# Feed-forward block product (seven-product Strassen-Winograd scheme): new order of weight chunks and products, swapped token halves, fused operand preparation, and new PSUM placement around the first block quad

A Trainium2 kernel in Tile, reviewed for correctness before it was run.

## The reference

~~~python
import math
import jax, jax.numpy as jnp
from jax import lax
import numpy as np
D_MODEL = 1024
BATCH = 1
SEQ = 512
DEPTH = 2
HEAD_DIM = 64
CONV_CH = 256
CONV_K = 31
SC_CH = 256
SC_K = 3
SWA_Q_HEADS = 4
SWA_KV_HEADS = 2
WINDOW = 128
BLOCK = 128
FOX_HEADS = 4
N_BUCKETS = 32
MAX_DISTANCE = 128
D_FF = 2816
N_BRANCH = 4
EPS = 1e-6
NEG_INF = -1e30
SWA_COLS = (SWA_Q_HEADS + 2 * SWA_KV_HEADS) * HEAD_DIM
FOX_COLS = 3 * FOX_HEADS * HEAD_DIM + FOX_HEADS
_SIZES = (CONV_CH, CONV_CH,
          SC_CH, SC_CH, SC_CH,
          SWA_Q_HEADS * HEAD_DIM, SWA_KV_HEADS * HEAD_DIM, SWA_KV_HEADS * HEAD_DIM,
          FOX_HEADS * HEAD_DIM, FOX_HEADS * HEAD_DIM, FOX_HEADS * HEAD_DIM, FOX_HEADS,
          N_BRANCH * D_MODEL)
SPLITS = tuple(int(s) for s in np.cumsum(_SIZES)[:-1])
IN_COLS = int(sum(_SIZES))
kernel_name = "hybrid_gated_conformer_shortconv_swa_fox"
def _rmsnorm(x, g):
    xf = x.astype(jnp.float32)
    y = xf * lax.rsqrt(jnp.mean(xf * xf, axis=-1, keepdims=True) + EPS)
    return (y * g.astype(jnp.float32)).astype(x.dtype)
def _layernorm(x, g, b):
    xf = x.astype(jnp.float32)
    mu = jnp.mean(xf, axis=-1, keepdims=True)
    var = jnp.mean(jnp.square(xf - mu), axis=-1, keepdims=True)
    y = (xf - mu) * lax.rsqrt(var + EPS)
    return (y * g.astype(jnp.float32) + b.astype(jnp.float32)).astype(x.dtype)
def _swiglu(x, w_gate, w_up, w_down):
    return (jax.nn.silu(x @ w_gate) * (x @ w_up)) @ w_down
def _causal_depthwise_conv(x, w):
    k = w.shape[0]
    return lax.conv_general_dilated(
        x, w[:, None, :].astype(x.dtype), window_strides=(1,), padding=[(k - 1, 0)],
        dimension_numbers=("NWC", "WIO", "NWC"), feature_group_count=x.shape[-1])
def _t5_bucket(dist):
    max_exact = N_BUCKETS // 2
    d = jnp.maximum(dist, 1).astype(jnp.float32)
    large = max_exact + (jnp.log(d / max_exact) / math.log(MAX_DISTANCE / max_exact)
                         * (N_BUCKETS - max_exact)).astype(jnp.int32)
    large = jnp.minimum(large, N_BUCKETS - 1)
    return jnp.where(dist < max_exact, dist, large)
def _sliding_window_attention(q, k, v, sink, rel_bias):
    b, t, hq, dh = q.shape
    hkv = k.shape[2]
    grp = hq // hkv
    nb = t // BLOCK
    qb = q.reshape(b, nb, BLOCK, hkv, grp, dh)
    kb = k.reshape(b, nb, BLOCK, hkv, dh)
    vb = v.reshape(b, nb, BLOCK, hkv, dh)
    pad = ((0, 0), (1, 0), (0, 0), (0, 0), (0, 0))
    kk = jnp.concatenate([jnp.pad(kb, pad)[:, :-1], kb], axis=2)
    vv = jnp.concatenate([jnp.pad(vb, pad)[:, :-1], vb], axis=2)
    s = jnp.einsum("bnqhgd,bnkhd->bnhgqk", qb, kk,
                   preferred_element_type=jnp.float32) * (dh ** -0.5)
    qi = jnp.arange(BLOCK)[:, None] + BLOCK
    ki = jnp.arange(2 * BLOCK)[None, :]
    dist = qi - ki
    local_ok = (dist >= 0) & (dist < WINDOW)
    blk_ok = (jnp.arange(nb)[:, None, None] > 0) | (ki[None] >= BLOCK)
    mask = local_ok[None] & blk_ok
    bias = rel_bias[_t5_bucket(jnp.maximum(dist, 0))]
    bias = bias.transpose(2, 0, 1).reshape(hkv, grp, BLOCK, 2 * BLOCK).astype(jnp.float32)
    s = jnp.where(mask[None, :, None, None], s + bias, NEG_INF)
    sk = sink.astype(jnp.float32).reshape(hkv, grp)[:, :, None, None]
    m = jnp.maximum(jnp.max(s, axis=-1, keepdims=True), sk)
    p = jnp.exp(s - m)
    p = p / (jnp.sum(p, axis=-1, keepdims=True) + jnp.exp(sk - m))
    o = jnp.einsum("bnhgqk,bnkhd->bnqhgd", p.astype(v.dtype), vv)
    return o.reshape(b, t, hq * dh)
def _forgetting_attention(q, k, v, log_f):
    b, t, h, dh = q.shape
    nb = t // BLOCK
    cum = jnp.cumsum(log_f, axis=1)
    cum_k = cum.transpose(0, 2, 1)
    qb = q.reshape(b, nb, BLOCK, h, dh).transpose(1, 0, 2, 3, 4)
    cq = cum.reshape(b, nb, BLOCK, h).transpose(1, 0, 3, 2)
    kpos = jnp.arange(t)
    def one_block(args):
        q_blk, c_blk, bi = args
        s = jnp.einsum("bqhd,bkhd->bhqk", q_blk, k,
                       preferred_element_type=jnp.float32) * (dh ** -0.5)
        s = s + (c_blk[..., :, None] - cum_k[:, :, None, :])
        qpos = bi * BLOCK + jnp.arange(BLOCK)
        s = jnp.where(kpos[None, :] <= qpos[:, None], s, NEG_INF)
        p = jax.nn.softmax(s, axis=-1)
        return jnp.einsum("bhqk,bkhd->bqhd", p.astype(v.dtype), v)
    o = lax.map(one_block, (qb, cq, jnp.arange(nb)))
    return o.transpose(1, 0, 2, 3, 4).reshape(b, t, h * dh)
def _normal(k, shape, scale):
    return scale * jax.random.normal(k, shape, jnp.float32)
def setup_inputs(seed: int = 0) -> dict:
    key = jax.random.key(seed)
    ks = jax.random.split(key, 32)
    L, D = DEPTH, D_MODEL
    return {
        "x": _normal(ks[0], (BATCH, SEQ, D), 1.0),
        "rel_bias": _normal(ks[1], (N_BUCKETS, SWA_Q_HEADS), 0.5),
        "ffn1_norm": 1.0 + _normal(ks[2], (L, D), 0.05),
        "ffn1_w_gate": _normal(ks[3], (L, D, D_FF), D ** -0.5),
        "ffn1_w_up": _normal(ks[4], (L, D, D_FF), D ** -0.5),
        "ffn1_w_down": _normal(ks[5], (L, D_FF, D), D_FF ** -0.5),
        "mix_norm": 1.0 + _normal(ks[6], (L, D), 0.05),
        "w_in": _normal(ks[7], (L, D, IN_COLS), D ** -0.5),
        "b_forget": 3.0 + _normal(ks[8], (L, FOX_HEADS), 0.5),
        "conf_dw": _normal(ks[9], (L, CONV_K, CONV_CH), CONV_K ** -0.5),
        "conf_dw_b": _normal(ks[10], (L, CONV_CH), 0.02),
        "conf_ln_g": 1.0 + _normal(ks[11], (L, CONV_CH), 0.05),
        "conf_ln_b": _normal(ks[12], (L, CONV_CH), 0.02),
        "conf_w_out": _normal(ks[13], (L, CONV_CH, D), CONV_CH ** -0.5),
        "sc_conv": _normal(ks[14], (L, SC_K, SC_CH), SC_K ** -0.5),
        "sc_w_out": _normal(ks[15], (L, SC_CH, D), SC_CH ** -0.5),
        "swa_q_norm": 1.0 + _normal(ks[16], (L, HEAD_DIM), 0.05),
        "swa_k_norm": 1.0 + _normal(ks[17], (L, HEAD_DIM), 0.05),
        "swa_sink": _normal(ks[18], (L, SWA_Q_HEADS), 0.5),
        "swa_w_o": _normal(ks[19], (L, SWA_Q_HEADS * HEAD_DIM, D), (SWA_Q_HEADS * HEAD_DIM) ** -0.5),
        "fox_q_norm": 1.0 + _normal(ks[20], (L, HEAD_DIM), 0.05),
        "fox_k_norm": 1.0 + _normal(ks[21], (L, HEAD_DIM), 0.05),
        "fox_w_o": _normal(ks[22], (L, FOX_HEADS * HEAD_DIM, D), (FOX_HEADS * HEAD_DIM) ** -0.5),
        "w_out": _normal(ks[23], (L, D, D), D ** -0.5),
        "ffn2_norm": 1.0 + _normal(ks[24], (L, D), 0.05),
        "ffn2_w_gate": _normal(ks[25], (L, D, D_FF), D ** -0.5),
        "ffn2_w_up": _normal(ks[26], (L, D, D_FF), D ** -0.5),
        "ffn2_w_down": _normal(ks[27], (L, D_FF, D), D_FF ** -0.5),
    }
def reference(x, rel_bias, ffn1_norm, ffn1_w_gate, ffn1_w_up, ffn1_w_down, mix_norm, w_in,
              b_forget, conf_dw, conf_dw_b, conf_ln_g, conf_ln_b, conf_w_out, sc_conv, sc_w_out,
              swa_q_norm, swa_k_norm, swa_sink, swa_w_o, fox_q_norm, fox_k_norm, fox_w_o, w_out,
              ffn2_norm, ffn2_w_gate, ffn2_w_up, ffn2_w_down):
    bsz, t = x.shape[0], x.shape[1]
    for l in range(DEPTH):
        x = x + 0.5 * _swiglu(_rmsnorm(x, ffn1_norm[l]), ffn1_w_gate[l], ffn1_w_up[l], ffn1_w_down[l])
        h = _rmsnorm(x, mix_norm[l])
        z = h @ w_in[l]
        (c_a, c_b, s_b, s_c, s_x, a_q, a_k, a_v,
         f_q, f_k, f_v, f_f, z_gate) = jnp.split(z, SPLITS, axis=-1)
        u = c_a * jax.nn.sigmoid(c_b)
        u = _causal_depthwise_conv(u, conf_dw[l]) + conf_dw_b[l]
        u = jax.nn.silu(_layernorm(u, conf_ln_g[l], conf_ln_b[l]))
        p_conf = u @ conf_w_out[l]
        p_sc = (s_b * _causal_depthwise_conv(s_c * s_x, sc_conv[l])) @ sc_w_out[l]
        q = _rmsnorm(a_q.reshape(bsz, t, SWA_Q_HEADS, HEAD_DIM), swa_q_norm[l])
        k = _rmsnorm(a_k.reshape(bsz, t, SWA_KV_HEADS, HEAD_DIM), swa_k_norm[l])
        v = a_v.reshape(bsz, t, SWA_KV_HEADS, HEAD_DIM)
        p_swa = _sliding_window_attention(q, k, v, swa_sink[l], rel_bias) @ swa_w_o[l]
        q2 = _rmsnorm(f_q.reshape(bsz, t, FOX_HEADS, HEAD_DIM), fox_q_norm[l])
        k2 = _rmsnorm(f_k.reshape(bsz, t, FOX_HEADS, HEAD_DIM), fox_k_norm[l])
        v2 = f_v.reshape(bsz, t, FOX_HEADS, HEAD_DIM)
        log_f = jax.nn.log_sigmoid(f_f.astype(jnp.float32) + b_forget[l].astype(jnp.float32))
        p_fox = _forgetting_attention(q2, k2, v2, log_f) @ fox_w_o[l]
        g = jax.nn.sigmoid(z_gate).reshape(bsz, t, N_BRANCH, D_MODEL)
        merged = (g[:, :, 0] * p_conf + g[:, :, 1] * p_sc
                  + g[:, :, 2] * p_swa + g[:, :, 3] * p_fox)
        x = x + merged @ w_out[l]
        x = x + 0.5 * _swiglu(_rmsnorm(x, ffn2_norm[l]), ffn2_w_gate[l], ffn2_w_up[l], ffn2_w_down[l])
    return x
_drawn_inputs = setup_inputs
def setup_inputs(seed=0):
    import zlib
    import numpy as np
    out = dict(_drawn_inputs(seed))
    spreads = {}
    factors = {'conf_dw_b': 3.4,
     'conf_ln_b': 7.088,
     'swa_q_norm': 8.0,
     'swa_k_norm': 8.0,
     'swa_sink': 29.626,
     'fox_q_norm': 6.609,
     'fox_k_norm': 5.872}
    for name, (base, spread) in spreads.items():
        noise = np.random.default_rng([zlib.crc32(name.encode()), seed]).standard_normal(out[name].shape)
        drawn = base * np.exp(spread * noise) if base else spread * noise
        out[name] = __import__('jax').numpy.asarray(drawn.astype(out[name].dtype))
    for name, factor in factors.items():
        out[name] = (out[name] * factor).astype(out[name].dtype)
    return out
~~~

## The kernel before

This version passed the check below.

Parts that the change does not touch are left out, as marked.

~~~python
from collections import deque
from contextlib import ExitStack
import numpy as np
import concourse.bass as bass
from concourse import mybir
F32 = mybir.dt.float32
F32R = mybir.dt.float32r
BF16 = mybir.dt.bfloat16
I32 = mybir.dt.int32
AF = mybir.ActivationFunctionType
ALU = mybir.AluOpType
AX = mybir.AxisListType
P = 128
S = 512
NB = 4
D = 1024
KD = 8
FF = 2816
NF = 22
SEGS = ((0, 8), (8, 16), (16, 22))
PAD = 24
NSTD = 4
B11, B21, B22, T1, T3, T2, T4 = range(0, 1792, 256)
EPS = 1e-6
NEG = -1e30
O_N1, O_NM, O_N2 = 0, 8, 16
O_DW = 24
O_DWB = O_DW + 62
O_LNG = O_DWB + 2
O_LNB = O_LNG + 2
O_SC = O_LNB + 2
O_AQ = O_SC + 6
O_AK, O_FQ, O_FK = O_AQ + 1, O_AQ + 2, O_AQ + 3
O_SK = O_AK + 3
O_BF = O_SK + 4
NPAR = O_BF + 4
C_ONE = 0
C_ID = 128
C_TRI = 256
C_CM = 512
C_1 = 640
C_OH = 641
C_NEG = C_OH + 384
C_J = C_NEG + 384
NCST = C_J + P
SWA_PAIRS = ((0, 2), (1, 3))
NMM = 4
ZORDER = ("ca0", "cb0", "ca1", "cb1", "sc0", "A", "sx0", "sb0", "V", "sc1", "F", "sx1", "sb1")
GROUPS = {"A": 384, "V": 388, "F": 512}
NMM = 4
def _trunk(tc, xin, wst, wa, wv, wf, par, relb, cst, out):
    nc = tc.nc
    ctx = ExitStack()
    odd = ctx.enter_context(tc.tile_pool(name="odd", bufs=1))
    odd.tile([P, PAD], F32, tag="pad", name="pad")
    sb = ctx.enter_context(tc.tile_pool(name="sb", bufs=1))
    psp = ctx.enter_context(tc.tile_pool(name="ps", bufs=1, space=bass.MemoryType.PSUM))
    uid = [0]
    stage = {}
    def T(shape, dt, tag, bufs=1, pool=None):
        uid[0] += 1
        n = int(np.prod(shape[1:])) * (2 if dt == BF16 else 4)
        pool = stage[pool] if pool else odd if n % 2048 else sb
        return pool.tile(shape, dt, tag=tag, bufs=bufs, name=f"{tag}_{uid[0]}")
    def open_stage(*names):
        cx = ExitStack()
        for n in names:
            uid[0] += 1
            stage[n] = cx.enter_context(tc.tile_pool(name=f"{n}{uid[0]}", bufs=1))
        return cx
    def PSM():
        uid[0] += 1
        return psp.tile([P, S], F32, tag="mm", bufs=NMM, name=f"mm_{uid[0]}")
    def PSB():
        uid[0] += 1
        return psp.tile([P, S], F32, tag="bg", bufs=8 - NMM, name=f"bg_{uid[0]}")
    def TP():
        return T([P, S], F32, "tp", 4)
    def SP():
        return T([P, S], F32, "sp", 3)
    def SM(n):
        return T([P, n], F32, f"sm{n}", 6)
    def LT(i, dt=F32R):
        return T([P, S], dt, f"L{i}", pool=None if i in (24, 28) else "mix")
    def f(ap):
        return ap.bitcast(F32)
    active, waiting, small = [], deque(), deque()
    def step(g):
        try:
            next(g)
            return True
        except StopIteration:
            return False
# ... lines 94 to 104 left out
    V, A = nc.vector, nc.scalar
    mm = nc.tensor.matmul
    unit = [None]
    after_unit = mybir.DependencyInfo(mybir.DependencyClass.Sync, mybir.DependencyReason.DATA)
    def stt(o, i0, s, i1, a, b):
        return V.scalar_tensor_tensor(out=o, in0=i0, scalar=s, in1=i1, op0=a, op1=b)
    def ts(o, i0, s1, s2, a, b=None):
        if b is None:
            V.tensor_scalar(out=o, in0=i0, scalar1=s1, scalar2=None, op0=a)
        else:
            V.tensor_scalar(out=o, in0=i0, scalar1=s1, scalar2=s2, op0=a, op1=b)
    x = [T([P, S], F32, f"x{k}") for k in range(KD)]
    pt_ = T([P, 2 * NPAR], F32, "par")
    ct = T([P, C_OH], F32, "cst")
    nc.sync.dma_start(pt_, par)
    ones = ct[:, C_ONE:C_ONE + P]
    one = ct[:, C_1:C_1 + 1]
    ident = ct[:, C_ID:C_ID + P]
    tri = ct[:, C_TRI:C_TRI + 2 * P]
    def pc(l, o, n=1):
        return pt_[:, l * NPAR + o:l * NPAR + o + n]
    wg = {"A": wa, "V": wv, "F": wf}
    nchunk = wst.shape[0]
    RW, RX = ("ws0", "ws1"), tuple(f"X{i}" for i in range(5))
    HW, LW, HE, LE = ("h0", "h1", "h2"), ("l0", "l1", "l2"), ("h3", "h4"), ("l3",)
    items = []
    ci = 0
    def item(kind, n, srcs, q=False, raw=RW, a1=None, turn=0):
        items.append((kind, n, srcs, raw, q, a1 or (4 if q else 2), 3 if q else 2, turn))
    def chunk(kind="w", k=1, **kw):
        nonlocal ci
        item(kind, 1024, [wst[ci + i] for i in range(k)], **kw)
        ci += k
    def ffn_items():
        for _ in range(2 * NSTD):
            chunk()
        f0, nq, q = len(items), (NF - NSTD) // 2, 0
        both = RW + RX
        chunk("A11", q=True)
        for t0, t1 in SEGS:
            for t in range(max(t0, NSTD), t1, 2):
                kw = dict(q=True, raw=both, turn=f0)
                if q:
                    chunk("A12", **kw)
                else:
                    chunk("A12", q=True)
                chunk("S2", 2, a1=None if q else 2, **kw)
                item("S3", 1024, [], **kw)
                item("S1", 1024, [], **kw)
                q += 1
                if q < nq:
                    chunk("A11", **kw)
                else:
                    chunk(**kw)
                item("S4", 1024, [], **kw)
                if q == nq:
                    chunk(**kw)
                item("A22", 1024, [], **kw)
            for _ in range(t1 - t0 if t1 < NF else t1 - t0 - 2):
                if t1 < NF:
                    chunk(**kw)
                else:
                    chunk()
    for l in range(2):
        ffn_items()
        kc = {z: 4 * l for z in GROUPS}
        for z in ZORDER:
            if z in GROUPS:
                for _ in range(4):
                    item("w", 2 * GROUPS[z], [wg[z][kc[z]]])
                    kc[z] += 1
            else:
                chunk()
        for _ in range(4 * (2 + 8) + 8):
            chunk()
        ffn_items()
    assert ci == nchunk
    used, seq = {}, [0]
    def place(names):
        n = min(names, key=lambda m: used.get(m, 0))
        seq[0] += 1
        used[n] = seq[0]
        return n
    raws, heads, ready = {}, {}, {}
    pr, p1, p2, turn = [0], [0], [0], [0]
    blk = {}
    def wtile(names, dt):
        n = place(names)
        if n in HE + LE:
            return T([P, 1024], dt, n, pool="ffn")
        return T([P, 1024], dt, *((n,) if n in RX else (n[:-1], 2 if n in RW else 3)))
    def load_raw(i):
        kind, n, srcs, raw = items[i][:4]
        raws[i] = []
        for src in srcs:
            t = wtile(raw, F32)[:, 0:n]
            nc.sync.dma_start(t, src)
            raws[i].append(t)
        pr[0] = i + 1
    def make_head(i):
        kind, n, _, _, q = items[i][:5]
        while pr[0] <= i:
            load_raw(pr[0])
        r = raws.pop(i)
        if kind == "S2":
            blk["A21"], blk["A22"] = r
            s1, s2 = T([P, 1024], F32, "X5"), T([P, 1024], F32, "X6")
            V.tensor_add(s1, *r)
            V.tensor_add(s2, s1, blk["A11"])
            blk["S1"], blk["S2"], src = s1, s2, s2
        elif kind == "S3":
            src = T([P, 1024], F32, "X7")
            V.tensor_add(src, blk["A11"], blk["A21"])
        elif kind == "S4":
            src = blk["S2"]
            V.tensor_add(src, src, blk["A12"])
        elif r:
            blk[kind] = src = r[0]
        else:
            src = blk[kind]
        hi = wtile(HW + HE if q else HW, F32R)[:, 0:n]
        A.copy(hi, src)
        heads[i] = (src, hi)
        p1[0] = i + 1
    def make_rest(i):
        src, hi = heads.pop(i)
        lo = wtile(LW + LE if items[i][4] else LW, F32R)[:, 0:items[i][1]]
        V.tensor_sub(lo, src, f(hi))
        ready[i] = (hi, lo)
        p2[0] = i + 1
    def nextw():
        n = turn[0]
        while True:
            i, j = p1[0], p2[0]
            if i < len(items) and i <= n + items[i][5] and i - j < 2:
                make_head(i)
                while pr[0] < len(items) and pr[0] <= i + 3 and items[pr[0]][7] and items[pr[0]][7] <= n:
                    load_raw(pr[0])
            elif j < i and j <= n + items[j][6]:
                make_rest(j)
            else:
                break
        turn[0] += 1
        return ready.pop(n)
    def load_first():
        ts_ = []
# ... lines 251 to 262 left out
        for h in range(2):
            sl = slice(512 * h, 512 * h + 512)
            for t in ts_:
                split(t[1][:, sl], t[2][:, sl], t[0][:, sl])
            for k in (1, 2, 3) if h == 0 else (4, 5, 6, 7):
                norm_split(st, k)
# ... lines 269 to 273 left out
    def mm3(ps, w, xx, first, last):
        mm(ps, lhsT=w[0], rhs=xx[0], start=first, stop=False)
        mm(ps, lhsT=w[0], rhs=xx[1], start=False, stop=False)
        unit[0] = mm(ps, lhsT=w[1], rhs=xx[0], start=False, stop=last)
    def split(o_hi, o_lo, src):
        A.copy(o_hi, src)
        V.tensor_sub(o_lo, src, f(o_hi))
    def rsq(v, n):
        r, t = SM(n), SM(n)
        ri = r.bitcast(I32)
        ts(ri, v.bitcast(I32), 1, None, ALU.logical_shift_right)
        ts(ri, ri, -1, 0x5F3759DF, ALU.mult, ALU.add)
        for _ in range(3):
            stt(t, r, -0.5, r, ALU.mult, ALU.mult)
            V.tensor_mul(t, t, v)
            stt(r, t, 1.5, r, ALU.add, ALU.mult)
        return r
    def row_factor(src, scale, eps, res):
        ps = PSB()
        for j in range(NB):
            mm(ps[:, j:j + 1], lhsT=src[:, j * P:(j + 1) * P], rhs=one, start=True, stop=True)
        v = SM(NB)
        ts(v, ps[:, 0:NB], scale, eps, ALU.mult, ALU.add)
        r = rsq(v, NB)
        yield
        ps = PSB()
        for j in range(NB):
            nc.tensor.transpose(ps[:, j * P:(j + 1) * P], r[:, j:j + 1].to_broadcast([P, P]), ident)
        A.copy(res, ps)
    class Norm:
        pass
# ... lines 305 to 313 left out
    def norm_split(st, k):
        g = pc(st.l, st.off + k)
        hi, lo = xpair(st, k)
        A.activation(hi, x[k], AF.Identity, scale=g)
        stt(lo, x[k], g, f(hi), ALU.mult, ALU.subtract)
        st.x.append((hi, lo))
        norm_sq(st, k)
# ... lines 321 to 332 left out
    def renorm(st):
        st.x = []
        for k in range(KD):
            y = TP()
            hi, lo = xpair(st, k)
            stt(y, x[k], pc(st.l, st.off + k), st.rb, ALU.mult, ALU.mult)
            split(hi, lo, y)
            st.x.append((hi, lo))
    def proj(st, w, ps):
        for k in range(KD):
            mm3(ps, (w[0][:, k, :], w[1][:, k, :]), st.x[k], k == 0, k == KD - 1)
    def proj2(st, wa, pa, wb, pb, ticks=(4, 6)):
        for k in range(KD):
            for w, ps in ((wa, pa), (wb, pb)):
                mm3(ps, (w[0][:, k, :], w[1][:, k, :]), st.x[k], k == 0, k == KD - 1)
            if k in ticks:
                tick()
    def down(hs, mg, nk, after):
        pss = [PSM() for _ in range(4)]
        for kc in range(nk):
            w = kt(nextw(), S)
            for c in range(4):
                for kk in range(2):
                    mm3(pss[c], (w[0][:, kk, c * P:(c + 1) * P], w[1][:, kk, c * P:(c + 1) * P]),
                        hs[2 * kc + kk], kc == 0 and kk == 0, kc == nk - 1 and kk == 1)
                if kc == nk - 1:
                    after(4 * mg + c, pss[c])
            yield
    def ffn(st, nxt, fin=None, first=False):
        cx = open_stage("ffn", "tf")
        T([P, 16], F32, "off", pool="tf")
        th, tl = ([T([P, 1808], F32R, f"{n}{k}", pool="tf") for k in range(4)] for n in ("th", "tl"))
        def halves(k):
            y = T([P, 2 * S], F32, "cc", 2, pool="ffn")
            ta, tb = SP(), SP()
            for i in range(2):
                stt(y[:, S * i:S * i + S], x[k + 4 * i], pc(st.l, st.off + k + 4 * i), st.rb, ALU.mult, ALU.mult)
            b = [y[:, 256 * i:256 * i + 256] for i in range(4)]
            split(th[k][:, B11:B11 + 256], tl[k][:, B11:B11 + 256], b[0])
            V.tensor_sub(ta[:, 0:256], b[0], b[1])
            V.tensor_sub(ta[:, 256:S], b[1], b[3])
            A.copy(th[k][:, B21:B21 + S], y[:, S:2 * S])
            A.copy(th[k][:, T1:T1 + S], ta)
            stt(tb[:, 0:256], ta[:, 0:256], -1.0, b[3], ALU.mult, ALU.subtract)
            V.tensor_add(tb[:, 256:S], b[2], tb[:, 0:256])
            A.copy(th[k][:, T2:T2 + S], tb)
            for o, src in ((B21, y[:, S:2 * S]), (T1, ta), (T2, tb)):
                V.tensor_sub(tl[k][:, o:o + S], src, f(th[k][:, o:o + S]))
        def product(ps, w, o, first=False):
            for s in range(2):
                for k in range(4):
                    c = slice(256 * k + P * s, 256 * k + P * s + P)
                    d, t0, t1 = ps[:, 256 * s:256 * s + 256], th[k][:, o:o + 256], tl[k][:, o:o + 256]
                    mm(d, lhsT=w[0][:, c], rhs=t0, start=first and s == 0 and k == 0, stop=False,
                       skip_group_check=True)
                    mm(d, lhsT=w[0][:, c], rhs=t1, start=False, stop=False, skip_group_check=True)
                    mm(d, lhsT=w[1][:, c], rhs=t0, start=False, stop=s == 1 and k == 3, skip_group_check=True)
        def gu(t):
            return t.rearrange("p (s c) -> p s c", s=2)
        def begin():
            w, a, c11 = nextw(), PSB(), SP()
            product(a, w, B11, True)
            A.copy(c11, a)
            return a, c11
        nxtq = [None]
        hs, late = [], []
        def put(us):
            i = 2 * len(hs)
            h, hl = (T([P, S], F32R, f"hs{j}", pool="ffn") for j in (i, i + 1))
            split(h, hl, us)
            hs.append((h, hl))
        def hidden(pg, pu, rb):
            sg, us = TP(), TP()
            V.tensor_mul(sg, pg, rb)
            A.activation(sg, sg, AF.Silu)
            V.tensor_mul(us, pu, rb)
            V.tensor_mul(us, us, sg)
            put(us)
        def quad(t, fill=None):
            a, c11 = nxtq[0] or begin()
            while late:
                hidden(*late.pop())
            w, b = nextw(), PSM()
            product(b, w, B21, True)
            V.tensor_add(c11, c11, b)
            w = nextw()
            product(a, w, T2)
            cc = T([P, 2 * S], F32, "cc", 2, pool="ffn").rearrange("p (s h c) -> p s h c", s=2, h=2)
            A.copy(cc[:, :, 0, :], gu(a))
            w, c = nextw(), PSB() if fill else PSM()
            product(c, w, T3, True)
            w = nextw()
            product(a, w, T1)
            A.copy(cc[:, :, 1, :], gu(a))
            V.tensor_sub(cc[:, :, 1, :], gu(c), cc[:, :, 1, :])
            nxtq[0] = next(fill) if fill else begin()
            w = nextw()
            product(a, w, B22)
            sg = TP()
            A.activation(sg[:, 0:256], c11[:, 0:256], AF.Silu)
            A.activation(sg[:, 256:S], a[:, 0:256], AF.Silu)
            V.tensor_mul(sg[:, 0:256], sg[:, 0:256], c11[:, 256:S])
            V.tensor_mul(sg[:, 256:S], sg[:, 256:S], a[:, 256:S])
            put(sg)
            if fill:
                next(fill)
            w = nextw()
            product(c, w, T4)
            V.tensor_sub(cc[:, :, 0, :], gu(c), cc[:, :, 0, :])
            sg = TP()
            A.activation(sg, cc[:, 0].rearrange("p h c -> p (h c)"), AF.Silu)
            V.tensor_mul(sg, sg, cc[:, 1].rearrange("p h c -> p (h c)"))
            put(sg)
        for t0, t1 in SEGS:
            hs.clear()
            for t in range(t0, min(NSTD, t1)):
                wg, wu = kt(nextw()), kt(nextw())
                pg, pu = PSM(), PSM()
                if t < 1:
                    proj2(st, wg, pg, wu, pu)
                else:
                    halves(t)
                    if t < NSTD - 1:
                        proj(st, wg, pg)
                        proj(st, wu, pu)
                    else:
                        proj2(st, wg, pg, wu, pu, ())
                if t == 0:
                    halves(0)
                if t < NSTD - 1:
                    hidden(pg, pu, st.rb)
                else:
                    late.append((pg, pu, st.rb))
                tick()
            last = t1 == NF
            def after(d, ps):
                stt(x[d], ps, 0.5, x[d], ALU.mult, ALU.add)
                if last and nxt is not None:
                    norm_split(nxt, d)
                if last and fin is not None:
                    fin(d)
            if first and t0 == NSTD * 2:
                spawn(setup())
            dn = [down(hs, mg, (t1 - t0) // 2, after) for mg in range(2)]
            for t in range(max(NSTD, t0), t1, 2):
                quad(t, dn[0] if t + 2 == NF else None)
                tick()
            for g in dn:
                for _ in g:
                    pass
            if last and nxt is not None:
                spawn(norm_end(nxt))
        cx.close()
    bias = T([P, 4, 256], F32, "bias")
    def setup():
        rt = T([32, 4], F32, "rt")
        nc.gpsimd.dma_start(rt, relb)
        oh = TP()
        nc.gpsimd.dma_start(oh[0:32, 0:384], cst[0:32, C_OH:C_OH + 384])
        ng = TP()
        nc.gpsimd.dma_start(ng[0:4, 0:384], cst[0:4, C_NEG:C_NEG + 384])
        yield
        ps = PSB()
        mm(ps[0:4, 0:384], lhsT=rt, rhs=oh[0:32, 0:384], start=True, stop=True)
        br = TP()
        V.tensor_add(br[0:4, 0:384], ps[0:4, 0:384], ng[0:4, 0:384])
        scr = tc.dram_tile([4, 384], F32, name="toep")
        nc.gpsimd.dma_start(scr, br[0:4, 0:384])
        nc.gpsimd.dma_start(bias, bass.AP(tensor=scr.tensor, offset=scr.offset, ap=[[1, P], [384, 4], [1, 256]]))
        turn_ = T([P, S], F32, "hs15", pool="ffn")[:, 0:P]
        nc.gpsimd.dma_start(turn_, cst[:, C_J:C_J + P])
        yield
        for i in range(2):
            ps, b = PSB(), bias[:, 2 * i:2 * i + 2, :].rearrange("p h c -> p (h c)")
            mm(ps, lhsT=turn_, rhs=b, start=True, stop=True)
            A.copy(b, ps)
    def mixer(l, st, nxt):
        cx = open_stage("mix", "mpt", "modd")
        T([P, 16], F32, "off", pool="mpt")
        cacc = [None, None]
        uu = [None, None]
        def conv_tap(c, j):
            def go():
                w, src = pc(l, O_DW + c * 31 + j), uu[c][:, j:j + S]
                if j == 0:
                    cacc[c] = T([P, S], F32, f"cacc{c}", pool="mix")
                    A.activation(cacc[c], src, AF.Identity, bias=pc(l, O_DWB + c), scale=w)
                else:
                    i = stt(cacc[c], src, w, cacc[c], ALU.mult, ALU.add)
                    tc.add_manual_dep(i.ins, unit[0].ins.name, after_unit, reason="paced")
            return go
        def glu(c, pa, pb):
            sg, ca = TP(), TP()
            V.tensor_mul(ca, pa, st.rb)
            if c == 0:
                V.tensor_mul(sg, pb, st.rb)
                A.activation(sg, sg, AF.Sigmoid)
            else:
                A.activation(sg, pb, AF.Sigmoid)
            u = T([P, 30 + S], F32, f"u{c}", pool="modd")
            uu[c] = u
            V.memset(u[:, 0:30], 0.0)
            V.tensor_mul(u[:, 30:30 + S], ca, sg)
            small.extend(conv_tap(c, j) for j in range(31))
            if c == 1:
                small.append(lambda: spawn(layernorm()))
        confT = []
        def layernorm():
            q0, q1, r = SP(), SP(), SP()
            V.tensor_add(q0, cacc[0], cacc[1])
            yield
            ps = PSB()
            mm(ps, lhsT=ones, rhs=q0, start=True, stop=True)
            for c in range(2):
                stt(cacc[c], ps, -4.0, cacc[c], ALU.mult, ALU.add)
            A.activation(q0, cacc[0], AF.Square)
            A.activation(q1, cacc[1], AF.Square)
# ... lines 550 to 552 left out
            for c in range(2):
                y, sg = TP(), TP()
                V.tensor_mul(y, cacc[c], r)
                ts(y, y, pc(l, O_LNG + c), pc(l, O_LNB + c), ALU.mult, ALU.add)
                A.activation(sg, y, AF.Sigmoid)
                V.tensor_mul(y, y, sg)
                hi, lo = LT(20 + 2 * c), LT(21 + 2 * c)
                split(hi, lo, y)
                confT.append((hi, lo))
                yield
        def qk_rsq(pv, nq, n):
            v = T([P, NB, n], F32, f"v{n}")
            for j in range(NB):
                sq = TP()
                A.activation(sq[:, 0:64 * n], pv[j][:, 0:64 * n], AF.Square)
                V.tensor_reduce(v[:, j, :], sq[:, 0:64 * n].rearrange("p (h c) -> p h c", c=64), AX.X, ALU.add)
            ts(v[:, :, 0:nq], v[:, :, 0:nq], 1.0, 64 * EPS, ALU.mult, ALU.add)
            ts(v[:, :, nq:n], v[:, :, nq:n], 1.0 / 64, EPS, ALU.mult, ALU.add)
            r = rsq(v.rearrange("p j h -> p (j h)"), NB * n)
            return r.rearrange("p (j h o) -> p j h o", j=NB, o=1)
        def qk_put(ps, g, hi, lo, done):
            A.activation(hi, ps, AF.Identity, scale=g)
            stt(lo, ps, g, f(hi), ALU.mult, ALU.subtract)
            done.append((hi, lo))
        cum = {}
        def forget():
            z = fl.rearrange("p j h -> p (j h)")
            ab, e, w, t = SM(16), SM(16), SM(16), SM(16)
            ts(ab, z, -1.0, None, ALU.mult)
            V.tensor_tensor(out=ab, in0=ab, in1=z, op=ALU.min)
            A.activation(e, ab, AF.Exp)
            ts(w, e, 1.0, None, ALU.add)
            A.activation(t, w, AF.Ln)
            stt(e, w, -1.0, e, ALU.add, ALU.subtract)
            V.reciprocal(w, w)
            V.tensor_mul(e, e, w)
            V.tensor_sub(t, t, e)
            stt(t, z, 0.0, t, ALU.min, ALU.subtract)
            cq, ck = T([P, NB, 4, 2], F32, "cq"), T([P, NB, 4, 2], F32, "ck")
            V.memset(cq, 1.0)
# ... lines 593 to 595 left out
            yield
            ps = PSB()
            mm(ps[:, 0:16], lhsT=tri[:, 0:P], rhs=t, start=True, stop=False)
            for j in range(1, NB):
                mm(ps[:, 4 * j:16], lhsT=tri[:, P:2 * P], rhs=t[:, 0:16 - 4 * j], start=False, stop=j == NB - 1)
            c = ps[:, 0:16].rearrange("p (j h o) -> p j h o", j=NB, o=1)
            V.tensor_copy(cq[:, :, :, 0:1], c)
            ts(ck[:, :, :, 1:2], c, -1.0, None, ALU.mult)
            cum["q"], cum["k"] = cq, ck
        fo = [(None, None), (None, None)]
        ptile = {}
        def fox_unit(h, i):
                W = (i + 1) * P
                N = max(W, 256)
                qs_ = slice(i * P, (i + 1) * P)
                ps = PSB()
                (qh, ql), (kh, kl) = qf[h], qf[4 + h]
                mm(ps[:, 0:N], lhsT=qh[:, qs_], rhs=kh[:, 0:N], start=True, stop=False)
                mm(ps[:, 0:N], lhsT=qh[:, qs_], rhs=kl[:, 0:N], start=False, stop=False)
                mm(ps[:, 0:N], lhsT=ql[:, qs_], rhs=kh[:, 0:N], start=False, stop=True)
                V.tensor_add(ps[:, qs_], ps[:, qs_], ct[:, C_CM:C_CM + P])
                nm, sm = SM(1), SM(1)
                V.tensor_reduce(nm, ps[:, 0:W], AX.X, ALU.max, negate=True)
                p = SP()
                A.activation(p[:, 0:W], ps[:, 0:W], AF.Exp, bias=nm, accum_out=sm)
                V.reciprocal(sm, sm)
                A.activation(p[:, 0:W], p[:, 0:W], AF.Identity, scale=sm)
                yield
                if i == 0:
                    ptile["h"] = T([P, 2048], F32R, "pth", pool="mpt").rearrange("p (q j c) -> p q j c", q=4, j=4)
                    ptile["l"] = T([P, 2048], F32R, "ptl", pool="mpt").rearrange("p (q j c) -> p q j c", q=4, j=4)
                    V.memset(f(ptile["h"][:, 2, 3, :]), 0.0)
                    V.memset(f(ptile["l"][:, 2, 3, :]), 0.0)
# ... lines 629 to 653 left out
        def swa_unit(pr, n):
                W = P if n == 0 else 256
# ... lines 656 to 737 left out
        def qk_a(pv):
# ... lines 739 to 753 left out
            for pr in range(2):
                waiting.extend(swa_unit(pr, n) for n in range(NB))
                waiting.append(swa_out(pr))
        def qk_f(pv):
            zs = [[LT(j, F32)[:, 0:264].rearrange("p (h c) -> p h c", c=66),
                   LT(4 + j, F32)[:, 0:264].rearrange("p (h c) -> p h c", c=66)] for j in range(NB)]
            for j in range(NB):
                for s_ in range(2):
                    A.copy(zs[j][s_][:, :, 0:64], pv[j][:, 256 * s_:256 * s_ + 256].rearrange("p (h c) -> p h c", c=64))
            r = qk_rsq(pv, 4, 8)
            for j in range(NB):
                for s_ in range(2):
                    z = zs[j][s_][:, :, 0:64]
                    V.tensor_mul(z, z, r[:, j, 4 * s_:4 * s_ + 4].to_broadcast([P, 4, 64]))
            for _ in range(4):
                yield
# ... lines 770 to 772 left out
            for t in range(8):
                if t % 2 == 0:
                    yield
                ps = PSB()
                for j in range(NB):
                    nc.tensor.transpose(ps[0:66, j * P:(j + 1) * P], zs[j][t // 4][:, t % 4, :], ident)
                b = 8 + 2 * t if t < 4 else 22 + 2 * t
                qk_put(ps[0:66, :], pc(l, (O_FQ, O_FK)[t // 4])[0:66], LT(b)[0:66, :], LT(b + 1)[0:66, :], qf)
            for h in range(4):
                waiting.extend(fox_unit(h, i) for i in range(NB))
                waiting.append(fox_out(h))
        def evacuate(z, ps):
            c = int(z[-1])
            if z in ("ca0", "ca1"):
                zp[z] = ps
            elif z in ("cb0", "cb1"):
                glu(c, zp[f"ca{c}"], ps)
            elif z in ("sc0", "sc1"):
                su = T([P, 2 + S], F32, "su", pool="modd")
                zp["su"] = su
                V.memset(su[:, 0:2], 0.0)
                A.copy(su[:, 2:2 + S], ps)
            elif z in ("sx0", "sx1"):
                su = zp["su"]
                V.tensor_mul(su[:, 2:2 + S], su[:, 2:2 + S], ps)
            else:
                su, t = zp["su"], TP()
                A.activation(t, su[:, 0:S], AF.Identity, scale=pc(l, O_SC + 3 * c))
                for j in (1, 2):
                    stt(t, su[:, j:j + S], pc(l, O_SC + 3 * c + j), t, ALU.mult, ALU.add)
                V.tensor_mul(t, t, ps)
                hi, lo = LT(22 + 2 * c), LT(23 + 2 * c)
                split(hi, lo, t)
                scT.append((hi, lo))
        wa, wb = kt(nextw()), kt(nextw())
        pa, pb_ = PSM(), PSM()
        proj2(st, wa, pa, wb, pb_)
        evacuate("ca0", pa)
        evacuate("cb0", pb_)
        for z in ZORDER[2:]:
            if z in GROUPS:
                group(z)
                continue
            w, ps = kt(nextw()), PSM()
            proj(st, w, ps)
            if z == "ca1":
# ... lines 819 to 823 left out
        mslots = (8, 10, 12, 14, 16, 18, 26, 28)
        def branch(ops, kind, rates):
            for mg in range(2):
                wo = kt(nextw(), S)
                for c in range(4):
                    d = 4 * mg + c
                    w, pg, pp = kt(nextw()), PSM(), PSM()
                    proj(st, w, pg)
                    for kk in range(2):
                        mm3(pp, (wo[0][:, kk, c * P:(c + 1) * P], wo[1][:, kk, c * P:(c + 1) * P]),
                            ops[kk], kk == 0, kk == 1)
                    sg = TP()
                    A.activation(sg, pg, AF.Tanh, scale=0.5)
                    if kind == 0:
                        mg_[d] = LT(d, F32)
                        stt(mg_[d], sg, 1.0, pp, ALU.add, ALU.mult)
                    else:
                        stt(sg, sg, 1.0, pp, ALU.add, ALU.mult)
                        V.tensor_add(mg_[d], mg_[d], sg)
                    if kind == 3:
                        hi, lo = LT(mslots[d]), LT(mslots[d] + 1)
                        split(hi, lo, mg_[d])
                        mT.append((hi, lo))
                    tick(*rates)
# ... lines 848 to 855 left out
        def after(d, ps):
            stt(x[d], ps, 0.5, x[d], ALU.mult, ALU.add)
            norm_split(nxt, d)
        for mg in range(2):
# ... lines 860 to 864 left out
    V.memset(warm, 0.0)
    A.activation(SM(1), warm[:, 0:1], AF.Silu)
    ps = PSB()
    for _ in range(13):
        mm(ps, lhsT=warm[:, 0:P], rhs=warm, start=True, stop=True)
    st = norm_begin(0, O_N1)
    load_first()
    for l in range(2):
        sm_ = norm_begin(l, O_NM)
        ffn(st, sm_, first=l == 0)
        s2 = norm_begin(l, O_N2)
        mixer(l, sm_, s2)
        if l == 0:
            st = norm_begin(1, O_N1)
            ffn(s2, st)
        else:
            ffn(s2, None, lambda d: nc.sync.dma_start(out[:, d, :], x[d]))
    ctx.close()
def _buckets():
# ... lines 884 to 895 left out
    c[:, C_1] = 1.0
    c[p, C_J + P - 1 - p] = 1.0
    b = _buckets()
    for e in range(384):
        dist = 255 - e
        if 0 <= dist < P:
            c[b[dist], C_OH + e] = 1.0
        else:
            c[:, C_NEG + e] = NEG
    return c
def _tiles_k8(w):
    n = w.shape[1] // P
    return w.reshape(KD, P, n, P).transpose(2, 1, 0, 3).reshape(n, P, 1024)
def _tiles_k2(w):
    kc = w.shape[0] // 256
    return w.reshape(kc, 2, P, 2, S).transpose(3, 0, 2, 1, 4).reshape(2, kc, P, 1024)
def _arrays(i):
    chunks, groups = [], {z: [] for z in GROUPS}
    def ffn(l, n):
        wg, wu = i[f"ffn{n}_w_gate"][l], i[f"ffn{n}_w_up"][l]
        g, u = _tiles_k8(wg), _tiles_k8(wu)
        d = _tiles_k2(i[f"ffn{n}_w_down"][l])
        def block(k, t):
            b = np.stack([w[512 * k:512 * k + 512, P * t:P * t + P].reshape(4, P, P) for w in (wg, wu)])
            return b.transpose(2, 1, 0, 3).reshape(P, 1024)
        for t in range(NSTD):
            chunks.extend([g[t], u[t]])
        chunks.append(block(0, NSTD))
        for t0, t1 in SEGS:
            for t in range(max(t0, NSTD), t1, 2):
                chunks.extend([block(1, t), block(0, t + 1), block(1, t + 1)])
                if t + 2 < NF:
                    chunks.append(block(0, t + 2))
            for mg in range(2):
                chunks.extend(d[mg, t0 // 2:t1 // 2])
    par = []
    rep = lambda a: np.broadcast_to(a[None], (P, a.shape[0]))
    col = lambda a: np.tile(a, 2)[:, None]
    one = lambda a: np.concatenate([a, np.ones_like(a)])[:, None]
    for l in range(2):
        w = i["w_in"][l]
        ffn(l, 1)
        sl = lambda a, n=P: np.arange(a, a + n)
        cols = {"V": np.concatenate([sl(1664), sl(2304, 256), sl(2560, 4)]), "F": sl(1792, 512),
                "A": np.concatenate([sl(1280 + 64 * h, 64) for p in SWA_PAIRS for h in p] + [sl(1536)])}
        for c in range(2):
            for z, o in (("ca", 0), ("cb", 256), ("sb", 512), ("sc", 768), ("sx", 1024)):
                cols[f"{z}{c}"] = sl(o + P * c)
        chunks.extend(_tiles_k8(w[:, np.concatenate([cols[z] for z in ZORDER if z not in GROUPS])]))
        for z, n in GROUPS.items():
            groups[z].append(w[:, cols[z]].reshape(4, 2, P, n).transpose(0, 2, 1, 3).reshape(4, P, 2 * n))
        gates = _tiles_k8(w[:, 2564:])
        so = i["swa_w_o"][l].reshape(4, 64, D)[[0, 2, 1, 3]].reshape(256, D)
        for b, wo in ((1, i["sc_w_out"][l]), (2, so), (3, i["fox_w_o"][l]), (0, i["conf_w_out"][l])):
            o = _tiles_k2(wo)
            for mg in range(2):
                chunks.append(o[mg, 0])
                chunks.extend(gates[b * 8 + 4 * mg:b * 8 + 4 * mg + 4])
        o = _tiles_k2(i["w_out"][l])
        for mg in range(2):
            chunks.extend(o[mg])
        ffn(l, 2)
        par += [i["ffn1_norm"][l].reshape(KD, P).T, i["mix_norm"][l].reshape(KD, P).T,
                i["ffn2_norm"][l].reshape(KD, P).T]
# ... lines 960 to 965 left out
    return {
        "xin": i["x"][0].T.reshape(KD, P, S).transpose(1, 0, 2),
        "wst": np.stack(chunks),
        "wa": np.concatenate(groups["A"]),
        "wv": np.concatenate(groups["V"]),
# ... lines 971 to 975 left out
def kernel(**inputs):
# ... lines 977 to 982 left out
    for name, a in _arrays({k: np.asarray(v) for k, v in inputs.items()}).items():
        a = np.ascontiguousarray(a)
        arrays[name] = a
        args.append(nc.dram_tensor(name, a.shape, mybir.dt.from_np(a.dtype), kind="ExternalInput").ap())
    args.append(nc.dram_tensor("out", (P, KD, S), F32, kind="ExternalOutput").ap())
# ... lines 988 to 993 left out
~~~

## The change

The change reorders each feed-forward quad so that S3, S2 and S1 are built one weight chunk at a time, which frees the A11 raw tile earlier and needs one addition per combination. The token halves are relabelled so that B11, B22 and B21 lie side by side, and the high and low parts of all seven right-hand operands are then made with two copies and two subtractions. Two of the four block outputs come out negated, and the sign is absorbed by `scale=-1.0` in the Silu and a -1 in the final multiply. The hidden work of two standard tiles is postponed into the first quad, whose temporary sums move to the other PSUM tag.

~~~diff
--- before.py
+++ after.py
@@ -19,9 +19,9 @@
 NF = 22
 SEGS = ((0, 8), (8, 16), (16, 22))
 PAD = 24
 NSTD = 4
-B11, B21, B22, T1, T3, T2, T4 = range(0, 1792, 256)
+B11, B22, B21, T1, T3, T2, T4 = range(0, 1792, 256)
 EPS = 1e-6
 NEG = -1e30
 O_N1, O_NM, O_N2 = 0, 8, 16
 O_DW = 24
@@ -144,13 +144,13 @@
         for t0, t1 in SEGS:
             for t in range(max(t0, NSTD), t1, 2):
                 kw = dict(q=True, raw=both, turn=f0)
                 if q:
-                    chunk("A12", **kw)
+                    chunk("S3", **kw)
                 else:
-                    chunk("A12", q=True)
-                chunk("S2", 2, a1=None if q else 2, **kw)
-                item("S3", 1024, [], **kw)
+                    chunk("S3", q=True, a1=1)
+                chunk("S2", a1=None if q else 2, **kw)
+                chunk("A12", a1=None if q else 3, **kw)
                 item("S1", 1024, [], **kw)
                 q += 1
                 if q < nq:
                     chunk("A11", **kw)
@@ -205,17 +205,19 @@
         kind, n, _, _, q = items[i][:5]
         while pr[0] <= i:
             load_raw(pr[0])
         r = raws.pop(i)
-        if kind == "S2":
-            blk["A21"], blk["A22"] = r
-            s1, s2 = T([P, 1024], F32, "X5"), T([P, 1024], F32, "X6")
-            V.tensor_add(s1, *r)
-            V.tensor_add(s2, s1, blk["A11"])
-            blk["S1"], blk["S2"], src = s1, s2, s2
-        elif kind == "S3":
+        if kind == "S3":
+            blk["A21"], = r
+            blk["S3"] = src = T([P, 1024], F32, "X5")
+            V.tensor_add(src, blk["A11"], blk["A21"])
+        elif kind == "S2":
+            blk["A22"], = r
+            blk["S2"] = src = T([P, 1024], F32, "X6")
+            V.tensor_add(src, blk["S3"], blk["A22"])
+        elif kind == "S1":
             src = T([P, 1024], F32, "X7")
-            V.tensor_add(src, blk["A11"], blk["A21"])
+            V.tensor_add(src, blk["A21"], blk["A22"])
         elif kind == "S4":
             src = blk["S2"]
             V.tensor_add(src, src, blk["A12"])
         elif r:
@@ -362,23 +364,20 @@
         cx = open_stage("ffn", "tf")
         T([P, 16], F32, "off", pool="tf")
         th, tl = ([T([P, 1808], F32R, f"{n}{k}", pool="tf") for k in range(4)] for n in ("th", "tl"))
         def halves(k):
-            y = T([P, 2 * S], F32, "cc", 2, pool="ffn")
-            ta, tb = SP(), SP()
+            y, t4 = (T([P, 2 * S], F32, "cc", 2, pool="ffn") for _ in range(2))
             for i in range(2):
                 stt(y[:, S * i:S * i + S], x[k + 4 * i], pc(st.l, st.off + k + 4 * i), st.rb, ALU.mult, ALU.mult)
-            b = [y[:, 256 * i:256 * i + 256] for i in range(4)]
-            split(th[k][:, B11:B11 + 256], tl[k][:, B11:B11 + 256], b[0])
-            V.tensor_sub(ta[:, 0:256], b[0], b[1])
-            V.tensor_sub(ta[:, 256:S], b[1], b[3])
-            A.copy(th[k][:, B21:B21 + S], y[:, S:2 * S])
-            A.copy(th[k][:, T1:T1 + S], ta)
-            stt(tb[:, 0:256], ta[:, 0:256], -1.0, b[3], ALU.mult, ALU.subtract)
-            V.tensor_add(tb[:, 256:S], b[2], tb[:, 0:256])
-            A.copy(th[k][:, T2:T2 + S], tb)
-            for o, src in ((B21, y[:, S:2 * S]), (T1, ta), (T2, tb)):
-                V.tensor_sub(tl[k][:, o:o + S], src, f(th[k][:, o:o + S]))
+            b12, b, b22, b21 = y[:, 0:256], y[:, 256:1024], y[:, S:S + 256], y[:, S + 256:2 * S]
+            A.copy(th[k][:, B11:B11 + 768], b)
+            V.tensor_sub(t4[:, 0:S].rearrange("p (i c) -> p i c", i=2), y[:, 256:768].rearrange("p (i c) -> p i c", i=2),
+                         b12.rearrange("p (i c) -> p i c", i=1).to_broadcast([P, 2, 256]))
+            stt(t4[:, S:S + 256], t4[:, 0:256], -1.0, b22, ALU.mult, ALU.subtract)
+            stt(t4[:, S + 256:2 * S], t4[:, S:S + 256], -1.0, b21, ALU.mult, ALU.subtract)
+            A.copy(th[k][:, T1:T1 + 1024], t4)
+            V.tensor_sub(tl[k][:, B11:B11 + 768], b, f(th[k][:, B11:B11 + 768]))
+            V.tensor_sub(tl[k][:, T1:T1 + 1024], t4, f(th[k][:, T1:T1 + 1024]))
         def product(ps, w, o, first=False):
             for s in range(2):
                 for k in range(4):
                     c = slice(256 * k + P * s, 256 * k + P * s + P)
@@ -409,40 +408,41 @@
             V.tensor_mul(us, us, sg)
             put(us)
         def quad(t, fill=None):
             a, c11 = nxtq[0] or begin()
+            psum = PSB if late or fill else PSM
             while late:
-                hidden(*late.pop())
-            w, b = nextw(), PSM()
+                hidden(*late.pop(0))
+            w, c = nextw(), psum()
+            product(c, w, T3, True)
+            w = nextw()
+            product(a, w, T2)
+            cc = T([P, 2 * S], F32, "cc", 2, pool="ffn").rearrange("p (s h c) -> p s h c", s=2, h=2)
+            A.copy(cc[:, :, 1, :], gu(a))
+            w, b = nextw(), PSM() if fill else psum()
             product(b, w, B21, True)
             V.tensor_add(c11, c11, b)
             w = nextw()
-            product(a, w, T2)
-            cc = T([P, 2 * S], F32, "cc", 2, pool="ffn").rearrange("p (s h c) -> p s h c", s=2, h=2)
+            product(a, w, T1)
             A.copy(cc[:, :, 0, :], gu(a))
-            w, c = nextw(), PSB() if fill else PSM()
-            product(c, w, T3, True)
-            w = nextw()
-            product(a, w, T1)
-            A.copy(cc[:, :, 1, :], gu(a))
-            V.tensor_sub(cc[:, :, 1, :], gu(c), cc[:, :, 1, :])
+            V.tensor_add(cc[:, :, 0, :], gu(c), cc[:, :, 0, :])
             nxtq[0] = next(fill) if fill else begin()
             w = nextw()
             product(a, w, B22)
             sg = TP()
-            A.activation(sg[:, 0:256], c11[:, 0:256], AF.Silu)
-            A.activation(sg[:, 256:S], a[:, 0:256], AF.Silu)
-            V.tensor_mul(sg[:, 0:256], sg[:, 0:256], c11[:, 256:S])
-            V.tensor_mul(sg[:, 256:S], sg[:, 256:S], a[:, 256:S])
+            A.activation(sg[:, 256:S], c11[:, 0:256], AF.Silu)
+            A.activation(sg[:, 0:256], a[:, 0:256], AF.Silu)
+            V.tensor_mul(sg[:, 256:S], sg[:, 256:S], c11[:, 256:S])
+            V.tensor_mul(sg[:, 0:256], sg[:, 0:256], a[:, 256:S])
             put(sg)
             if fill:
                 next(fill)
             w = nextw()
             product(c, w, T4)
-            V.tensor_sub(cc[:, :, 0, :], gu(c), cc[:, :, 0, :])
+            V.tensor_add(cc[:, :, 1, :], gu(c), cc[:, :, 1, :])
             sg = TP()
-            A.activation(sg, cc[:, 0].rearrange("p h c -> p (h c)"), AF.Silu)
-            V.tensor_mul(sg, sg, cc[:, 1].rearrange("p h c -> p (h c)"))
+            A.activation(sg, cc[:, 0].rearrange("p h c -> p (h c)"), AF.Silu, scale=-1.0)
+            stt(sg, sg, -1.0, cc[:, 1].rearrange("p h c -> p (h c)"), ALU.mult, ALU.mult)
             put(sg)
         for t0, t1 in SEGS:
             hs.clear()
             for t in range(t0, min(NSTD, t1)):
@@ -458,9 +458,9 @@
                     else:
                         proj2(st, wg, pg, wu, pu, ())
                 if t == 0:
                     halves(0)
-                if t < NSTD - 1:
+                if t < NSTD - 2:
                     hidden(pg, pu, st.rb)
                 else:
                     late.append((pg, pu, st.rb))
                 tick()
@@ -922,9 +922,9 @@
             chunks.extend([g[t], u[t]])
         chunks.append(block(0, NSTD))
         for t0, t1 in SEGS:
             for t in range(max(t0, NSTD), t1, 2):
-                chunks.extend([block(1, t), block(0, t + 1), block(1, t + 1)])
+                chunks.extend([block(0, t + 1), block(1, t + 1), block(1, t)])
                 if t + 2 < NF:
                     chunks.append(block(0, t + 2))
             for mg in range(2):
                 chunks.extend(d[mg, t0 // 2:t1 // 2])
~~~

## The check

The check is the build for the chip, then a run in the instruction-level simulator with its race detector on. The run must end, and the outputs must be finite and agree with the reference within bounds. The ways it can end:

A. it passes
B. a data race: two accesses to the same memory (SBUF, PSUM or DRAM) that nothing orders, a PSUM bank conflict among them
C. a semaphore race: a wait that different increments can meet, or an increment or clear that is not ordered with a wait and can change what the wait sees
D. deadlock or hang: instructions wait on each other for ever, whether the build finds the cycle, the simulator stops, or the run times out
E. NaN or inf turns up in an output or on the way
F. wrong values: finite, but they differ from the reference by more than the check allows
G. a read of memory that was never written or still holds another tile's data, or an access out of bounds
H. the build refuses the kernel: no space, an operand or instruction that the hardware rules do not allow, or a check of the builder such as low-precision accumulation
I. the chip stops the program with an error

## The review, before the run

**Algebra.** `halves` now names y[0:256]=B12, y[256:512]=B11, y[512:768]=B22 and y[768:1024]=B21, so column 1 is the second token half. The 768-wide copy from y[256:1024] lands as B11, B22, B21 at 0, 256 and 512, matching the new `range`. t4 holds T1=B11-B12, T3=B22-B12, T2=B12-B11-B22, T4=B11-B12+B22-B21, in the order of offsets 768, 1024, 1280, 1536.

- After A11·B11 and S2·T2, a = A11(B12-B22)+(A21+A22)(B12-B11-B22), saved in half 1 of `cc`.
- After S1·T1, a = A11(B12-B22)-(A21+A22)B22. Adding c=(A11+A21)(B22-B12) gives -(A21·B12+A22·B22), the first token half negated.
- After S4·B22, a = A11·B12+A12·B22, first half. It goes to `sg[:, 0:256]`, and `c11` goes to `sg[:, 256:S]`.
- c+A22·T4 plus the saved half gives -(A21·B11+A22·B21), second half negated.

`scale=-1.0` and `stt(sg, sg, -1.0, ...)` undo both signs. The result is correct.

**Weight order.** The host emits block(0,t+1), block(1,t+1), block(1,t) = A21, A22, A12. The items S3, S2, A12 consume them in that order. The `nextw()` calls in `quad` follow S3, S2, A12, S1, next A11 or down, S4, optional down, A22, the same as the item list, including the last quad with `fill`.

**Combination tiles.** X6 is changed in place by S4 four items after S2. The `i - j < 2` rule puts S2's rest before that. X5 is last read by S3's own rest, after S2's add and before the next S3. The `blk` entries are overwritten only after their last head: A22 at position 7 against the next S2 at 9, A12 at 10 against S4 at 6.

**First quad against the normalised x pairs.** The early values 1, 2, 3 and the default 4 for S3, S2, A12 and S1 all resolve to n ≥ f0. X5, X6, X7 and the raw X tiles are therefore not written in the trace until every standard projection has been issued.

**Raw ring.** There are seven names. From load 2 on they repeat X0..X4, ws, ws in the first feed-forward block. In steady state A21 reuses A22 of two quads before, A12 reuses A11 of the previous quad, and A11 reuses A21 of the previous quad; each is finished. The awkward place is the end of segment 1: A11 is load 32 in X2, and the seventh down chunk, load 39, also wants X2. It must wait for the S3 add, which needs load 41 in X4, free after load 34. The earlier version had the same collision and needed loads 42 and 43, so the new dependence is shorter.

**h and l tiles.** Five heads and four lows are live at n=f0, against five and four slots.

**PSUM.** Tiles 2 and 3 are both in `late`, holding all four `mm` slots. `psum` is chosen before `late` is drained, so a, c, b and the next a take exactly four `bg` slots. The next quad's `mm` tiles follow the `hidden` reads. With `fill`, b is an `mm` tile already read before the four down sums start. `late.pop(0)` keeps `hs` in the order 2, 3, 4, 5. `start` is set once per bank, and the second half overwrites cleared bits, as the Trainium skill's PSUM page describes for `first_mm`.

**`cc`.** `halves` uses both slots and does not hold them past its own instructions. SP use falls.

**Operand rules.** Each add has at most one PSUM input. The least trusted line is `b12.rearrange(..., i=1).to_broadcast([P, 2, 256])`: the visible code otherwise broadcasts only the last dimension. A zero step in a middle dimension is an ordinary element step along the partition, and the shapes agree.

**Numerics.** The operands have the same magnitude and the same three-term high/low products as before.

Chances: A 90, B 1, C 0.5, D 3, E 0.5, F 2, G 1, H 2, I 0.

Forecast: A

## The result

The version passed the check. It also gave the right result on a Trainium2 chip.

## Which parts matter

Each of these was run through the same check:

- the change without its part at lines 23 to 23 (from `B11, B21, B22, T1, T3, T2, T4 = range(0, 1792, 256)`) of the kernel before: gave wrong values ("output 0 (1, 512, 1024): relative error 1.150e+00 (under 2e-2 is asked for); farthest at (0, 242, 207): 5.660328388214111 for -5.946182727813721")
- the change without its part at lines 148 to 217 (from `chunk("A12", **kw)`) of the kernel before: gave wrong values ("output 0 (1, 512, 1024): relative error 1.313e+00 (under 2e-2 is asked for); farthest at (0, 303, 433): -2.7437539100646973 for 9.30964469909668")

## Why

**Right-hand operands.** With B12 = `y[:, 0:256]`, the slice `y[:, 256:1024]` holds B11, B22, B21 in that order. One copy, `A.copy(th[k][:, B11:B11 + 768], b)`, is right only if the offsets run in the same order. `B11, B22, B21, T1, T3, T2, T4 = range(0, 1792, 256)` makes them so.

The run without that line decides this: relative error 1.150e+00. With the old order the name `B21` points at B22's columns and the reverse. `c11` then becomes A11·B11 + A12·B22, and the last product into `a` uses B21.

The other four operands fill t4 in the order T1, T3, T2, T4, which did not change:
- T1 = B11−B12
- T3 = B22−B12
- T2 = −T1−B22
- T4 = −T2−B21

**Weight order.** The host now emits `block(0, t + 1), block(1, t + 1), block(1, t)`, that is A21, A22, A12. The items take S3, S2, A12, and `quad` multiplies in that order. The run without the item and `make_head` part gave relative error 1.313e+00. There the item named A12 receives A21, and the pair meant as A21, A22 receives A22, A12. In addition `quad` takes S3, S2, A12 where that item list gives A12, S2, S3. Both versions consume three chunks here, so `assert ci == nchunk` cannot see the mix-up.

**Signs.** After S1·T1, `a` is A11(B12−B22) − (A21+A22)B22. Adding c = (A11+A21)(B22−B12) leaves −(A21·B12+A22·B22). The other half comes out as −(A21·B11+A22·B21). `scale=-1.0` restores the gate inside Silu, and the factor −1 in the last `stt` restores the up half. Losing either one would give finite wrong values (not run).

**Token halves.** Column 1 of B is now the second token half. Hence `c11` goes to `sg[:, 256:S]` and `a` to `sg[:, 0:256]`, and index 0 of `h` in `cc` is the first token half. Keeping the old slices would swap the tokens of those hidden rows (not run).

**Combination tiles.** `V.tensor_add(src, src, blk["A12"])` for S4 rewrites S2's tile. The condition `i - j < 2` puts S2's `make_rest` before it in code, so Tile orders the read before the write.

**PSUM.** `t < NSTD - 2` leaves tiles 2 and 3 in `late`: four `mm` tiles against NMM = 4. Tile 2 takes over tile 0's two slots and tile 3 takes tile 1's, and both earlier `hidden` calls come first in code. Had tile 1 also been put off, tile 3 would need slots whose readers come later in code, and the build would depend on Tile placing those reads ahead of tile 3's matmuls (not run).

In the first quad `a`, `c`, `b` and the next `a` make four `bg` tiles against four slots. With `fill`, `c` stays on `bg`. On `mm` it would hold one of the four slots the down sums need, while its last read comes in code after their first writes (not run).

`late.pop(0)` keeps `hs` in tile order. With `pop()` tiles 2 and 3 would meet each other's down weights (not run).

**Raw tiles.** At the end of segment 1 a down chunk needs X2, which holds the A11 that the next S3 add reads. That add's own load, A21, comes later in code but under another tag, so it may be placed earlier. The build found an order.

**Not settled.** No run isolates the `quad` order, the sign handling, the `late` change or the host order alone. The passing error is not printed, nor is any timing.

## On a chip

The chip run gave the right result, so the numbers hold on silicon for that run. The PSUM page of the Trainium skill says that a wrongly placed `first_mm` yields wrong sums with no error, so a comparison with a reference such as this one is the evidence that counts for the half-bank `start` scheme in `product`. Nothing shown says how often the chip run was repeated or whether the new order is faster.

## The review in hindsight

The forecast was right. What decided it was carrying every accumulator through all seven products with the relabelled halves, then matching host chunks, items and `nextw()` calls one by one. The first run with a part left out breaks the match of operand names and data; the second breaks the match of host chunks, items and `nextw()` calls.

The raw-ring step is thinner than it reads. "The earlier version had the same collision" is a comparison. The step names X2 and X4 and says that X4 is free after load 34, but leaves unsaid that, the tags being different, the S3 load may be placed ahead of the blocked down load on the same `nc.sync` stream. At the end of segment 0, load 8 (A11) and load 15 (a down chunk) both fall on the `ws` tag, with the next S3 at load 17, but that tag has two slots, so load 15 can take load 14's slot and need not wait for that A11.

The doubt over `to_broadcast([P, 2, 256])` was fair to raise and is closed by the build, the check and the chip run.

## What to carry to other kernels

When one copy replaces several, compare the order of the offset names with the order of the data in the source slice; the run without the `range` line shows that a mismatch builds, ends and gives finite wrong values. When weights arrive as a queue, match the host order, the item list and the consuming calls as three lists, because a count check such as `assert ci == nchunk` passes with the order wrong. For a block product with fewer multiplications, write out the accumulator after every product, signs and halves included.
